# A change to a kernel

A Trainium2 kernel in raw Bass. Each change is traced through the code before it is run; then its result is given, and at the end why.

## The inputs

From the reference program:

~~~python
D_MODEL = 1024
BATCH = 1
SEQ = 512
DEPTH = 1
CTX_LEN = 256
GRID_W = 64
N_MIXERS = 2
EPS = 1e-6
N_MOD = 6
HG_EXPAND = 128
HG_HEADS = D_MODEL // HG_EXPAND
HG_DV = D_MODEL // HG_HEADS
HG_CHUNK = 64
N_HG_PROJ = 5
POOL_WINDOWS = (2, 4, 8, 16)
POOL_GROUPS = len(POOL_WINDOWS)
POOL_GDIM = D_MODEL // POOL_GROUPS
N_EXPERTS = 16
N_EXPERT_GROUPS = 4
EXPERTS_PER_GROUP = N_EXPERTS // N_EXPERT_GROUPS
TOP_K = 2
D_EXPERT = 256
DEPTH_2 = 2
CHUNK = 64
N_CONV_LAYERS = (DEPTH_2 + 1) // 2
N_GDN_LAYERS = DEPTH_2 // 2
CONV_WIDTH = 3
GDN_HEADS = 8
GDN_HEAD_DIM = D_MODEL // GDN_HEADS
GDN_QK_DIM = GDN_HEADS * GDN_HEAD_DIM
GDN_V_DIM = GDN_HEADS * GDN_HEAD_DIM
GDN_CONV_WIDTH = 4
GDN_IN_DIM = 2 * GDN_QK_DIM + 2 * GDN_V_DIM + 2 * GDN_HEADS
N_GROUPS = 8
EXPERTS_PER_GROUP_2 = 8
N_EXPERTS_2 = N_GROUPS * EXPERTS_PER_GROUP_2
D_EXPERT_2 = D_MODEL // 4
D_SHARED = D_MODEL // 2
MOE_BLOCK = 128
NORM_EPS = 1e-6
_drawn_inputs = setup_inputs
def setup_inputs(seed=0):
    out = dict(first_inputs(seed))
    for name, value in second_inputs(seed + 1).items():
        if name != "x":
            out[name + "_2"] = value
    return out
def setup_inputs(seed=0):
    import zlib
    import numpy as np
    out = dict(_drawn_inputs(seed))
    spreads = {}
    factors = {'ctx': 27.267,
     'c_ctx': 6.793,
     'hg_lb_bwd': 2.975,
     'gdn_norm_w_2': 14.11,
     'moe_group_b_2': 5.052,
     'moe_expert_b_2': 5.57,
     'hg_lb_fwd': 4.157}
    for name, (base, spread) in spreads.items():
        noise = np.random.default_rng([zlib.crc32(name.encode()), seed]).standard_normal(out[name].shape)
        drawn = base * np.exp(spread * noise) if base else spread * noise
        out[name] = __import__('jax').numpy.asarray(drawn.astype(out[name].dtype))
    for name, factor in factors.items():
        out[name] = (out[name] * factor).astype(out[name].dtype)
    return out
~~~

## The kernel

This version passes the check below. Parts that the changes do not touch are left out, as marked.

~~~python
F = 1024
NTOK = 512
NCTX = 256
EPS = 1e-6
class Dry:
    def __getattr__(self, name):
        return lambda *a, **k: self
    def __enter__(self):
        return self
    def __exit__(self, *a):
        return False
    def __gt__(self, other):
# ... lines 13 to 18 left out
    def mark(self, *label):
        self.n += 1
        if label:
            self.marks[label] = (self.sem, self.n)
        return self.sem, 1
# ... lines 24 to 27 left out
    def wait_ge(self, *marks):
        for m in marks:
            if m is not None and m[1] > self.passed.get(m[0], 0):
                self.e.wait_ge(m[0], m[1])
                self.passed[m[0]] = m[1]
# ... lines 33 to 50 left out
class Turn:
    def __init__(self, which, held):
        self.which, self.held, self.n = list(which), held, 0
    def take(self, done):
        i = self.which[self.n % len(self.which)]
        self.n += 1
        before, self.held[i] = self.held.get(i), done
        return i, before
def program(nc, I, out):
# ... lines 60 to 85 left out
    ident, ones, triS, b64 = (sb(n, [128, 128]) for n in ("ident", "ones", "triS", "b64"))
# ... lines 87 to 106 left out
    PS = ctx.enter_context(nc.psum_tensor("PS", [128, 8, 512], f32))
# ... lines 108 to 121 left out
    state = {}
    P, V, A, G = (Line(n, sem(n + "_done"), marks) for n in ("pe", "ve", "ac", "gp"))
    S = Line("sp", None, marks)
# ... lines 125 to 130 left out
    d_over = [[sem(f"d_over{j}_{i}") for i in range(n)] for j, n in enumerate((8, 8, 8))]
    def at(*label):
        m = marks.get(label)
        if m is None and not state["dry"]:
            raise KeyError(label)
        return m
    def fresh(dry):
        state.clear()
        state["dry"] = dry
        state["slots"], state["banks"], state["pairs"] = {}, {}, {}
        state["ring"] = {i: Arrive(s, marks) for i, s in enumerate(d_ring + d_more)}
# ... lines 142 to 146 left out
    def banks(*which):
        return Turn(which, state["banks"])
# ... lines 149 to 152 left out
    def bank(*label):
        return PS[:, bank_of.get(label, 0), :]
    def take(turn, *label, done=None):
        bank_of[label], before = turn.take(done or ("ev", *label))
        if before:
            P.wait_ge(at(*before))
        return PS[:, bank_of[label], :]
    def mm(o, l, r, st, sp):
        return P.e.matmul(o, l, r, start=st, stop=sp)
# ... lines 162 to 165 left out
    def tr(o, i):
        return P.e.transpose(o, i, ident[:, :])
    def act(o, i, f, *label, **kw):
        A.wait_ge(A.here())
        A.e.activation(o, i, f, **kw).then_inc(*A.mark(*label))
# ... lines 171 to 211 left out
    def load(turn, src, k, done, *label, n=2048):
        slot_of[label], before = turn.take(done)
# ... lines 214 to 223 left out
    def high(done, *label):
        pair_of[label], before = state["pairs"]["turn"].take(done)
        A.wait_ge(at("ld", *label), at(*before) if before else None)
        act(pair(*label)[0], unit(*label), ACT.Copy, "hi", *label)
# ... lines 228 to 231 left out
    def low_half(f, *label):
        hi, lo = pair(*label)
        c = slice(4 * f, 4 * f + 4)
# ... lines 235 to 285 left out
    def consts_gp():
        fill(ident[:, :], 0.0)
# ... lines 288 to 290 left out
        sel(ident[:, :], ident[:, :], [[-1, 128]], 0, 1, "ident", op=ALU.not_equal, fillv=1.0)
# ... lines 292 to 305 left out
        for o, m in zip((mbc, mbsc, idc, *levc), (mb, mbs, ident, *lev)):
            for half in (slice(0, 64), slice(64, 128)):
# ... lines 308 to 342 left out
    def mod_ac(n):
        g = n // 4
        if n % 4 == 3:
            A.wait_ge(at("ps", "mod", n), at("ps", "modt", g - 2) if g > 1 else None)
            act(mrows[g % 2], PS[:, 3, 0:256], ACT.Copy, "ev", "mod", g)
    def mod_ve(g):
        _, _, nv, bias, dest = MODS[g // 6]
        c = slice(8 * (g % 6), 8 * (g % 6) + 8)
# ... lines 351 to 367 left out
    def first_pe():
        turn = state["all"] = banks(0, 1, 2, 4, 5, 6, 7)
        b = take(turn, "cols")
        P.wait_ge(at("ident"), at("ld", "stage"))
# ... lines 372 to 407 left out
    def first_ac():
        A.wait_ge(at("ps", "cols"))
        act(cols[:, :], bank("cols"), ACT.Copy, "ev", "cols")
# ... lines 411 to 438 left out
    def value_pe():
# ... lines 440 to 442 left out
        for u in range(4):
            hi, lo = pair("v", u)
            P.wait_ge(at("hi", "v", u), at("lo", "v", u))
            for p in range(3):
                b = take(turn, "v", u, p)
                for t in (2 * p, 2 * p + 1):
                    c = slice(t * 128, (t + 1) * 128)
# ... lines 450 to 456 left out
    def value_ve():
        low("v", 0)
        for d, c0 in enumerate((LF, LB)):
# ... lines 460 to 488 left out
    def value_ac():
# ... lines 490 to 497 left out
        for k in range(8):
            act(h2[0][:, k, :], hT[:, k, :], ACT.Copy, "h2hi", k)
        for u in range(4):
            if u < 3:
                high(("ps", "v", u + 1, 2), "v", u + 1)
            for k in (2 * u, 2 * u + 1):
                A.wait_ge(at("h2", k))
                act(part(0)[:, k, :], h2[0][:, k, :].bitcast(f32), ACT.Copy, "hg2hi", k)
# ... lines 506 to 540 left out
    def half_sp(key, h, done):
        c0 = {"q": 0, 0: 2 * F, 1: 3 * F}[key] + 128 * h
        S.wait_ge(at(*done))
# ... lines 544 to 593 left out
    def scores_pe(it):
# ... lines 595 to 603 left out
        for p in range(4):
            for b in range(2):
                c = slice(p * 128 + 64 * b, p * 128 + 64 * b + 64)
# ... lines 607 to 610 left out
    def states_pe(it):
        h, d = it // 2, it % 2
        for s0 in (0, 4):
            b = take(state["body"], "kv", it, s0)
            P.wait_ge(at("ev", "kda", it), at("ev", "kdb", it))
            for x_, t in enumerate(state_order(d)[s0:s0 + 4]):
# ... lines 617 to 634 left out
    def hgrn_pe():
        state["q"], state["zl"], state["z"], state["body"] = banks(0), banks(1), banks(2), banks(*range(4, 8))
# ... lines 637 to 643 left out
        for it in range(16):
# ... lines 645 to 647 left out
            if it == 15:
                mod_turn_pe(17, state["body"])
                state["banks"][3] = ("ev", "mod", 17)
                state["all"] = banks(*ALL)
# ... lines 652 to 666 left out
    def split_ac(key, it, slot):
# ... lines 668 to 674 left out
        act(h2p[slot][0], hraw[key], ACT.Copy, "hi", *label)
# ... lines 676 to 679 left out
    def elem_ac(it):
# ... lines 681 to 694 left out
        act(T[0][:, 0:256], bank("z", it)[:, 0:256], ACT.Copy, "ev", "z", it)
        act(T[0][:, 256:768], bank("zl", it), ACT.Copy, "ev", "zl", it)
# ... lines 697 to 722 left out
    def turned_ac(it):
        A.wait_ge(at("ps", "kd", it))
        act(kdT[:, 4:6, :], tiles(bank("kdb", it)[:, 0:256]), ACT.Copy, "ev", "kdb", it)
    def output_ac(it):
        hc = slice(128 * (it // 2), 128 * (it // 2) + 128)
        A.wait_ge(at("ps", "o", it), at("zero"))
        act(og[:, :, hc], bank("o", it).rearrange("p (t c) -> p t c", c=128), ACT.Copy, "ev", "o", it)
# ... lines 730 to 821 left out
    def states_ve(it):
# ... lines 823 to 826 left out
        before = None
        for s0 in (0, 4):
            b = bank("kv", it, s0)
            V.wait_ge(at("ps", "kv", it, s0))
            some = state_order(d)[s0:s0 + 4]
            for x_, t in enumerate(some):
# ... lines 833 to 835 left out
                label = ("ev", "kv", it, s0) if x_ == len(some) - 1 else ()
# ... lines 837 to 841 left out
    def output_ve(it):
        if it % 2:
            hc = slice(128 * (it // 2), 128 * (it // 2) + 128)
# ... lines 845 to 907 left out
    def transposed2_ac(dst, name, ab_=None, full=None):
        for k in range(9):
# ... lines 910 to 912 left out
            if k:
                j = k - 1
                A.wait_ge(at("ps", name, j), at("ev", name, j) if full is not None else None)
                act(dst[0][:, j, :], full[:, j, :] if full is not None else bank(name, j), ACT.Copy, "hi", name, j)
    def row_gp(col, diag, name, *before):
        G.wait_ge(*before)
        gtt(diag.rearrange("p (k j) -> p k j", j=128), bc(ident[:, :].unsqueeze(1), 8, 128), bc(col.unsqueeze(2), 8, 128), ALU.mult, "diag", name)
# ... lines 920 to 924 left out
    def row_ac(dst, name):
        for n in range(2):
            A.wait_ge(at("ps", name, n))
            act(dst[:, n * 512:(n + 1) * 512], bank(name, n), ACT.Copy, "ev", name, n)
    latent = lambda k: (at("hg2hi", k), at("hg2lo", k))
    def gated_half_pe(a, name, u, p, turn, made):
# ... lines 931 to 933 left out
        for t in (2 * p, 2 * p + 1):
            c = slice(t * 128, (t + 1) * 128)
# ... lines 936 to 942 left out
    def gated_tiles_pe(a, name, turn, made):
        banks_ = [take(turn, name, "t", t) for t in range(2)]
        for t, u in ((0, 2), (1, 2), (0, 3), (1, 3), (2, 2), (2, 3), (3, 2), (3, 3)):
# ... lines 946 to 949 left out
            c, o = slice(t * 128, (t + 1) * 128), banks_[t][:, 256 * u - 512:256 * u - 256]
# ... lines 951 to 1006 left out
    def gate_ve():
# ... lines 1008 to 1020 left out
        for u in range(4):
# ... lines 1022 to 1025 left out
            for p in range(2):
                c = slice(256 * u, 256 * u + 256)
# ... lines 1028 to 1046 left out
    def turn_gated_ac(u):
        for k in (2 * u, 2 * u + 1):
            A.wait_ge(at("ps", "oT", k))
            act(oT[0][:, k, :], bank("oT", k), ACT.Copy, "hi", "oT", k)
# ... lines 1051 to 1070 left out
    def gate_gp():
# ... lines 1072 to 1075 left out
        for i, a in enumerate((ABS1[:, 32:48], abn[0][1], abn[1][1])):
# ... lines 1077 to 1079 left out
        for i, a in enumerate(abm):
            G.e.dma_start(a.rearrange("p (s k) -> p s k", k=8), ab_d[i].rearrange("s (p k) -> p s k", p=128),
                          allow_slow_non_contiguous=True).then_inc(*D("abp").next("ld", "abp"))
    XN, H2T = view(4096, 4, F), view(8192, 8, 512)
# ... lines 1084 to 1094 left out
    RTX = view(29768, 2048)
# ... lines 1096 to 1101 left out
    def norm_x(name, t):
        A.wait_ge(at("sq2", name, t))
        act(XN[:, t, :], x[:, t, :], ACT.Copy, "xn", name, t, scale=rs[:, 4 + t:5 + t])
# ... lines 1105 to 1187 left out
    class Moe:
        def __init__(self, i, before, NE, ab_, weights, shared, gate_col, router):
# ... lines 1190 to 1198 left out
            self.NR = 16 if i == 0 else 73
            self.place = RT0
            self.wr = wrt[:, 0:8 * self.NR].rearrange("p (k n) -> p k n", n=self.NR)
            self.hs2 = [slice(self.W * h, self.W * h + self.W) for h in range(self.G_)]
# ... lines 1203 to 1212 left out
            if i == 0:
                self.L, self.t1, self.t2 = tmp(4, 16), tmp(16), tmp(16)
# ... lines 1215 to 1225 left out
            self.bias = lbc[:, 0:self.NR]
# ... lines 1227 to 1261 left out
    def router_sp(m):
        if m.i:
            S.wait_ge(at("ps", "L", m.i - 1))
        c = 0
        for src in m.router:
            n = src.shape[1]
            S.e.dma_start(m.wr[:, :, c:c + n], src.rearrange("(p k) n -> p k n", p=128), allow_slow_non_contiguous=True).then_inc(*D(f"router{m.i}").next("router", m.i))
# ... lines 1269 to 1337 left out
    def moe_sp(m, turn):
        if m.shared:
            begin_sp(m, turn)
        else:
            moe_load(m, turn, 0, (0, 1))
            moe_load(m, turn, 1, (0, 1))
            state["slots"].update({8: m.after, 9: None, 10: None, 17: ("ps", "L", m.i), 18: ("ps", "L", m.i)})
# ... lines 1345 to 1375 left out
    def turn_pe(m, n):
        turn = state["units"]
# ... lines 1378 to 1381 left out
        i.then_inc(*P.mark("ps", "turn", m.i, n))
    def gate_up_pe(m, n, between=None):
        turn = state["units"]
        b2 = take(turn, "gu", m.i, n, 0), take(turn, "gu", m.i, n, 1)
        P.wait_ge(at("ev", "ta", m.i, n), at("ev", "tb", m.i, n))
        for w, b in enumerate(b2):
            P.wait_ge(*(at("ld", "m", m.i, n, w, h) for h in range(m.G_)))
            us = [unit("m", m.i, n, w, h) for h in range(m.G_)]
            for k in range(8):
                for h in range(m.G_):
                    i = mm(b[m.hs2[h], 0:256], XGT[n % 2][:, k, m.C * h:m.C * h + m.W], us[h][:, k, :], k == 0, k == 7)
            i.then_inc(*P.mark("ps", "gu", m.i, n, w))
            if between and w == 0:
                next(between, None)
    def hidden_pe(m, n):
        b = take(state["units"], "hid", m.i, n)
        P.wait_ge(at("ev", "gu", m.i, n, 1))
        for f in range(2):
            i = tr(b[:, f * 128:(f + 1) * 128], AA[n % 2][:, f * 128:(f + 1) * 128])
        i.then_inc(*P.mark("ps", "hid", m.i, n))
    def down_pe(m, n):
        turn = state["units"]
        b2 = take(turn, "down", m.i, n, 0), take(turn, "down", m.i, n, 1)
        P.wait_ge(at("ev", "hid", m.i, n), *(at("ld", "m", m.i, n, 2, h) for h in range(m.G_)))
        us = [unit("m", m.i, n, 2, h, k=2) for h in range(m.G_)]
        for f, b in enumerate(b2):
            for k in range(2):
                for h in range(m.G_):
                    i = mm(b[m.hs2[h], :], AT[n % 2][:, k, m.hs2[h]], us[h][:, k, f * 512:(f + 1) * 512], k == 0, k == 1)
            i.then_inc(*P.mark(*(("ps", "down", m.i, n) if f else ("ps", "down0", m.i, n))))
    def combine_pe(m, n):
        P.wait_ge(at("W", m.i, n), at("ev", "down", m.i, n, 1))
        for t in range(4):
            for f in range(2):
                b = take(state["units"], "cm", m.i, n, t, f)
                for j in range(2):
                    i = mm(b, WT[:, 128 * t:128 * t + 128], YP[j][:, 512 * f:512 * f + 512], j == 0, j == 1)
                i.then_inc(*P.mark("ps", "cm", m.i, n, t, f))
    def shared_pe(m):
        turn = state["side"]
        for p in range(2):
            for w in range(2):
                b2 = [take(turn, "sh", m.i, p, w, f) for f in range(2)]
                for h in range(2):
                    u = unit("sh", m.i, p, w, h, k=4, n=1024)
                    P.wait_ge(at("ld", "sh", m.i, p, w, h))
                    for f, b in enumerate(b2):
                        for k in range(4):
                            P.wait_ge(at("h2", m.i, 4 * h + k))
                            i = mm(b, u[:, k, f * 128:(f + 1) * 128], H2T[:, 4 * h + k, :], h + k == 0, h == 1 and k == 3)
                        if f:
                            i.then_inc(*P.mark("ps", "sh", m.i, p, w, h))
                        yield
        for t in range(4):
            for n in range(2):
                b = take(turn, "sd", m.i, t, n)
                P.wait_ge(at("ld", "sd", m.i, 0), at("ld", "sd", m.i, 1), at("ev", "sh", m.i, 1, 1, 1))
                for k in range(4):
                    i = mm(b, SHA[:, k, t * 128:(t + 1) * 128], unit("sd", m.i, k // 2, k=2)[:, k % 2, n * 512:(n + 1) * 512], k == 0, k == 3)
                i.then_inc(*P.mark("ps", "sd", m.i, t, n))
                yield
    BB = [view(o, 8, 128) for o in (24576, 23552, 23552)]
    def prep_pe(m):
        b = take(state["all"], "crow", m.i)
        P.wait_ge(at("bb", m.i), at("router", m.i))
        for k in range(8):
            i = mm(b[:, 0:m.NR], BB[m.i][:, k, :], m.wr[:, k, :], k == 0, k == 7)
        i.then_inc(*P.mark("ps", "crow", m.i))
    def prep_ve(m, step):
        if step == 0:
            V.wait_ge(at("ld", "abp"))
            cp(BB[m.i], bc(m.ab[:, 8:16].unsqueeze(2), 8, 128), "bb", m.i)
        else:
            b = bank("crow", m.i)
            V.wait_ge(at("ps", "crow", m.i))
            if m.i:
                rows_ = vec[:, m.place_b:m.place_b + 72]
                tt(m.bias[:, 0:72], b[:, 0:72], rows_, ALU.add)
                cp(m.bias[:, 72:73], b[:, 72:73], "ev", "crow", m.i)
            else:
# ... lines 1462 to 1472 stand in the diff
        M = m.M
        P.wait_ge(at("M", m.i), at("mz", m.i))
        mm(o[:, 0:5], trib[:, :], M[:, 0:5], True, False)
        mm(o[:, 1:5], onesb[:, :], M[:, 0:4], False, False)
        mm(o[:, 2:5], onesb[:, :], M[:, 0:3], False, False)
        mm(o[:, 3:5], onesb[:, :], M[:, 0:2], False, False)
        mm(o[:, 4:5], onesb[:, :], M[:, 0:1], False, True).then_inc(*P.mark("ps", "pos", m.i))
    def tokens_pe(m, name, n0, n1):
        b = take(state["units"], name, m.i, done=({"tok": "idx", "tok2": "idx2"}[name] if m.i == 0 else {"tok": "tokf", "tok2": "tokf2"}[name], m.i))
        o = b[0:m.R, 0:n1 - n0]
        op3, _, obp, obt = one_hots(m, n1 - n0)
        P.wait_ge(at("oh" + name, m.i))
        for n in range(8):
            mm(o, op3[:, n, :], obp[:, n, :], n == 0, False)
            i = mm(o, op3[:, n, :], obt[:, n, :], False, n == 7)
        i.then_inc(*P.mark("ps", name, m.i))
    def shares_pe(m, name, n):
        b = take(state["units"], name, m.i)
        op3, rows_ = share_hots(m, n)
        P.wait_ge(at("oh" + name, m.i))
        for j in range(8):
# ... lines 1494 to 1500 stand in the diff
            P.wait_ge(at("xn", m.before, t))
            for k in range(8):
                i = tr(b2[k // 4][:, (k % 4) * 128:(k % 4) * 128 + 128], XN[:, t, k * 128:(k + 1) * 128])
                if k % 4 == 3:
# ... lines 1505 to 1511 stand in the diff
        next(more, None)
        tokens_pe(m, "tok", 0, m.NS)
        for _ in range(2):
            next(more, None)
        if m.i == 0:
            row_pe(DIAG, ("row", m.i), state["side"])
        turn_pe(m, 0)
        for n in range(m.NP):
            early = int(n > 0 and side_steps(n) > 0)
            gate_up_pe(m, n, more if early else None)
            for _ in range(side_steps(n) - early):
                next(more, None)
            if m.shared and n == 0:
                shares_pe(m, "share", m.NS)
            if n:
                hidden_pe(m, n - 1)
            if m.shared is None and n + 1 < m.NP:
                turn_pe(m, n + 1)
            if n:
                down_pe(m, n - 1)
            if m.shared and n + 1 < m.NP:
                turn_pe(m, n + 1)
            if m.shared and n == m.NP - 1:
                hidden_pe(m, n)
            if m.shared and n:
                combine_pe(m, n - 1)
            if n == 1:
                tokens_pe(m, "tok2", m.NS, m.NB)
                if m.shared:
                    shares_pe(m, "share2", m.NV)
            if n == m.row_at:
                row_pe(DIAG, ("row", m.i), state["side"])
            if n == 6 and m.i == 0:
                row_pe(DIAG, "frow", state["side"])
        count = count_of(m, P)
        if m.shared is None:
            hidden_pe(m, m.NP - 1)
        down_pe(m, m.NP - 1)
        def one(n):
            turn_pe(m, n)
            if m.shared:
                combine_pe(m, n - 1)
            gate_up_pe(m, n)
            hidden_pe(m, n)
            down_pe(m, n)
        overflow(m, P, count, one)
        if m.shared:
            combine_pe(m, m.NB - 1)
    def turn_ve(m, n):
        i, b = n % 2, bank("ta", m.i, n)
        V.wait_ge(at("ps", "turn", m.i, n), at("ps", "gu", m.i, n - 2, 1) if n > 1 else None)
        for k in range(4):
            ts(XGT[i][:, k, :], b[:, k * 128:(k + 1) * 128], m.ab[:, k:k + 1], m.ab[:, 8 + k:9 + k], ALU.mult, ALU.add, "ev", "ta", m.i, n)
    def gate_up_ve(m, n):
        V.wait_ge(at("ps", "gu", m.i, n, 1), at("ev", "gu", m.i, n, 0), at("ps", "hid", m.i, n - 2) if n > 1 else None)
        tt(AA[n % 2].rearrange("s (k p) -> s k p", k=2), SG[n % 2].rearrange("s (p k) -> s k p", k=2),
           bank("gu", m.i, n, 1)[:, 0:256].rearrange("s (p k) -> s k p", k=2), ALU.mult, "ev", "gu", m.i, n, 1)
    def hidden_ve(m, n):
        V.wait_ge(at("ps", "hid", m.i, n), at("ps", "down", m.i, n - 2) if n > 1 else None)
        cp(AT[n % 2], bank("hid", m.i, n)[:, 0:256].rearrange("p (f s) -> p f s", s=128), "ev", "hid", m.i, n)
    def down_ve(m, n):
        if m.shared:
            for f in range(2):
                V.wait_ge(at("ps", "down" if f else "down0", m.i, n), at("hi", "y", m.i, n, f))
                stt(YP[1][:, 512 * f:512 * f + 512], bank("down", m.i, n, f), m.ws[:, n:n + 1], YP[0][:, 512 * f:512 * f + 512].bitcast(f32),
                    ALU.mult, ALU.subtract, "ev", "down", m.i, n, f)
            return
        V.wait_ge(at("ps", "down", m.i, n), at("y", m.i, n - 2) if n > 1 else at("ev", ("row", m.i), 1))
        for f in range(2):
            c = slice(512 * f, 512 * f + 512)
            tt(YB[n % 2][:, c], bank("down", m.i, n, f), GROW[:, c], ALU.mult, "ev", "down", m.i, n, f)
    def where_ve(m, n):
        V.wait_ge(at("ps", "cm", m.i, n - 1, 3, 1) if n else None)
        tt(WT.rearrange("p (t s) -> p t s", s=128), bc(iota[:, :].unsqueeze(1), 4, 128), bc(m.tokf[:, n, :].unsqueeze(2), 4, 128), ALU.is_equal, "W", m.i, n)
    def combine_ve(m, n, tiles=range(4)):
        for t in tiles:
            for f in range(2):
                o, b = XN[:, t, 512 * f:512 * f + 512], bank("cm", m.i, n, t, f)
                V.wait_ge(at("ps", "cm", m.i, n, t, f))
                if n:
# ... lines 1592 to 1620 left out
    def one_hots(m, n):
        op3 = RTX[:, 0:4 * m.R].bitcast(bf16).rearrange("p (t k) -> p t k", k=m.R)
        oba = RTX[:, 512:512 + 8 * n].rearrange("p (t k) -> p t k", k=n)
        obp, obt = (RTX[:, o:o + 4 * n].bitcast(bf16).rearrange("p (t k) -> p t k", k=n) for o in (768, 896))
# ... lines 1625 to 1655 left out
    def share_hots(m, n):
        op3 = RTX[:, 1024:2048].rearrange("p (t k) -> p t k", k=128)
        return op3, RTX[:, 640:640 + 8 * n].rearrange("p (t k) -> p t k", k=n)
# ... lines 1659 to 1665 left out
    def route_ve(m):
        NE, eg = m.NE, m.eg
        b3 = bank("L", m.i)[:, 0:4 * m.NR].rearrange("p (t n) -> p t n", n=m.NR)
        V.wait_ge(at("ps", "L", m.i))
        if m.i == 0:
            L = m.L
            tt(L, b3, bc(m.bias.unsqueeze(1), 4, 16), ALU.add, "ev", "L", m.i)
            V.wait_ge(at("Le"))
            ts(L, L, 1.0, None, ALU.add, None)
            recip(L, L)
            tt(m.el, L, bc(ROWV["rb"].unsqueeze(1), 4, 16), ALU.add)
# ... lines 1677 to 1699 left out
        if m.i:
            tt(m.sgate, b3[:, :, 72], bc(m.bias[:, 72:73], 4), ALU.add, "ev", "L", m.i)
# ... lines 1702 to 1707 left out
        cand = RTX[:, 1024:1024 + 8 * NE].rearrange("p (t n e) -> p t n e", n=2, e=NE)
# ... lines 1709 to 1715 left out
    def gates_of_ve(m, step):
        if m.i == 0:
            if step == 1:
                cand = RTX[:, 1024:1024 + 128].rearrange("p (t n e) -> p t n e", n=2, e=16)
                V.wait_ge(V.here())
                V.e.tensor_tensor(cand, m.oh.rearrange("p (t n) e -> p t n e", n=2), bc(m.L.unsqueeze(2), 4, 2, 16), ALU.mult).then_inc(*V.mark())
# ... lines 1722 to 1739 left out
    def more_places_ve(m, step):
        NE, NTH, NOV = m.NE, m.NTH, m.NOV
        if step == 0:
# ... lines 1743 to 1745 left out
            big = RTX[:, 1024:1024 + NE * NTH].rearrange("p (e n) -> p e n", n=NTH)
# ... lines 1747 to 1751 left out
            cand = RTX[:, 1024:1024 + 8 * NE].rearrange("p (t e) -> p t e", e=NE)
            tt(cand, m.oh, bc(m.ovs.unsqueeze(1), 8, NE), ALU.mult)
            red(f8(m.oo), cand, ALU.add)
        elif step == 1:
            pp, ee, oo, bb, ff = m.pp, m.ee, m.oo, m.bb, m.ff
            big = RTX[:, 1024:1024 + 8 * NTH].rearrange("p (e n) -> p e n", n=NTH)
# ... lines 1758 to 1773 left out
        elif step == 2:
            big = RTX[:, 0:NOV * NE].rearrange("p (j e) -> p j e", e=NE)
# ... lines 1776 to 1785 left out
    def h2T_ve(m, t):
        V.wait_ge(at("ps", "h2T", m.i, t, 0))
        cp(H2T[:, 0:4, t * 128:(t + 1) * 128], bank("h2T", m.i, t, 0).rearrange("p (k s) -> p k s", s=128), "ev", "h2T", m.i, t, 0)
# ... lines 1789 to 1807 left out
            if n:
                hidden_ve(m, n - 1)
            if m.shared is None and n + 1 < m.NP:
                turn_ve(m, n + 1)
            if n:
                down_ve(m, n - 1)
            if m.shared and n + 1 < m.NP:
                turn_ve(m, n + 1)
            if m.shared and n == m.NP - 1:
                hidden_ve(m, n)
            if m.shared and n:
                combine_ve(m, n - 1)
                where_ve(m, n)
            if n < 2:
                more_places_ve(m, n + 1)
        count = count_of(m, V)
        if m.shared is None:
            hidden_ve(m, m.NP - 1)
        down_ve(m, m.NP - 1)
        def one(n):
            turn_ve(m, n)
            if m.shared:
                combine_ve(m, n - 1)
                where_ve(m, n)
            gate_up_ve(m, n)
            hidden_ve(m, n)
            down_ve(m, n)
        overflow(m, V, count, one)
        if m.shared:
            name = f"m{m.i}"
            def post(t):
                V.wait_ge(at("sq", name, t), at("yg", m.i, t))
                stt(x[:, t, :], YG[t], rs[:, t:t + 1], x[:, t, :], ALU.mult, ALU.add, "x", name, t)
            combine_ve(m, m.NB - 1, (0, 1))
            for t in range(4):
                post(t)
                if t < 2:
                    combine_ve(m, m.NB - 1, (t + 2,))
                if t and m.i == 1:
                    norm_x_ve(name, t - 1)
            if m.i == 1:
                norm_x_ve(name, 3)
            return
        def mix(t):
            V.wait_ge(at("comb", m.i, 2 * t))
            stt(XN[:, t, :], m.ybuf[2 * t], m.w12[:, t, 0:1], x[:, t, :], ALU.mult, ALU.add)
            V.wait_ge(at("comb", m.i, 2 * t + 1))
            stt(x[:, t, :], m.ybuf[2 * t + 1], m.w12[:, t, 1:2], XN[:, t, :], ALU.mult, ALU.add, "mix", m.i, t)
        def final(t):
            V.wait_ge(at("sq", "m0", t))
            stt(x[:, t, :], x[:, t, :], rs[:, t:t + 1], FROW, ALU.mult, ALU.mult, "x", "m0", t)
        V.wait_ge(at("ev", ("row", m.i), 1), at("ev", "frow", 1))
        tiles_ve(mix, final)
    def turn_ac(m, n):
        i, b = n % 2, bank("tb", m.i, n)
        A.wait_ge(at("ps", "turn", m.i, n), at("ps", "gu", m.i, n - 2, 1) if n > 1 else None)
        for k in range(4, 8):
            act(XGT[i][:, k, :], b[:, (k - 4) * 128:(k - 3) * 128], ACT.Identity, "ev", "tb", m.i, n, scale=m.ab[:, k:k + 1], bias=m.ab[:, 8 + k:9 + k])
    def gate_up_ac(m, n):
        A.wait_ge(at("ps", "gu", m.i, n, 0), at("ev", "gu", m.i, n - 2, 1) if n > 1 else None)
        act(SG[n % 2], bank("gu", m.i, n, 0)[:, 0:256], ACT.Silu, "ev", "gu", m.i, n, 0)
    def down_ac(m, n):
        if m.shared:
            for f in range(2):
                A.wait_ge(at("ps", "down" if f else "down0", m.i, n), at("ps", "cm", m.i, n - 1, 3, 1) if n else at("ev", "share", m.i), at("ev", "share2", m.i) if n >= m.NS else None)
                act(YP[0][:, 512 * f:512 * f + 512], bank("down", m.i, n, f), ACT.Copy, "hi", "y", m.i, n, f, scale=m.ws[:, n:n + 1])
            return
        A.wait_ge(at("ev", "down", m.i, n, 1))
        A.e.dma_start(m.y_d[128 * n:128 * n + 128, :], YB[n % 2]).then_inc(*D(f"y{n % 2}").next("y", m.i, n))
    def shared_ac(m):
        for p in range(2):
            for j in range(8):
                if j == 3:
                    for f in range(2):
                        A.wait_ge(at("ps", "sh", m.i, p, 0, 1), at("ps", "gu", m.i, 0, 0))
                        act(SHA[:, 2 * p + f, :], bank("sh", m.i, p, 0, f), ACT.Silu, "ev", "sh", m.i, p, 0, f)
                yield
    def h2T_ac(m, t):
        A.wait_ge(at("xn", m.before, t))
        A.e.dma_start(xn_d[128 * t:128 * t + 128, :], XN[:, t, :]).then_inc(*D(f"xn_d{m.i}").next("xn_d", m.i))
# ... lines 1888 to 1893 stand in the diff
            act(m.L, m.L, ACT.Exp, "Le", scale=-1.0)
        else:
            A.wait_ge(at("ps", "L", m.i))
            for k in range(8):
                act(H2T[:, k, :], H2T[:, k, :], ACT.Identity, "h2", m.i, k, scale=m.ab[:, k:k + 1], bias=m.ab[:, 8 + k:9 + k])
            A.wait_ge(at("v2", m.i))
            act(m.gl, m.gl, ACT.Exp)
            act(m.sgate, m.sgate, ACT.Exp, scale=-1.0)
            act(m.v12[:, :, 1], m.v12[:, :, 1], ACT.Exp, "v2e", m.i)
        more = shared_ac(m) if m.shared else iter(())
        if m.i == 0:
            row_ac(GROW, ("row", m.i))
        turn_ac(m, 0)
        for n in range(m.NP):
            gate_up_ac(m, n)
            for _ in range(4 * (n == 0) + side_steps(n)):
                next(more, None)
            if n == m.NP - 1:
                for _ in more:
                    pass
                tables()
            if m.shared is None and n + 1 < m.NP:
                turn_ac(m, n + 1)
            if n:
                down_ac(m, n - 1)
            if m.shared and n + 1 < m.NP:
                turn_ac(m, n + 1)
            if n == m.row_at:
                row_ac(GROW, ("row", m.i))
            if n == 6 and m.i == 0:
                row_ac(FROW, "frow")
        count = count_of(m, A)
        down_ac(m, m.NP - 1)
        def one(n):
            turn_ac(m, n)
            gate_up_ac(m, n)
            tables()
            down_ac(m, n)
        overflow(m, A, count, one, D("y0"), D("y1"))
        name = f"m{m.i}"
        def first(t):
            A.wait_ge(at("ev", "cm", m.i, m.NB - 1, t, 1) if m.shared else at("mix", m.i, t))
            square(x[:, t, :] if m.i == 0 else XN[:, t, :], t, "sq", name, t)
        if m.i == 0:
            tiles_ac(name, first, lambda t: again_ac(name, t))
            return
        first(0)
        for t in range(4):
            if t < 3:
                first(t + 1)
            if m.i == 1:
                again_ac(name, t)
    def gather_gp(m, n):
        d = D(f"xg{n % 3}") if n < m.NP else state["over"][m.i][n - m.NS]
        G.wait_ge(at("idx" if n < m.NS else "idx2", m.i), at("xn_d", m.i), at("zx", m.i), at("ps", "turn", m.i, n - 3) if n > 2 else None)
        G.e.indirect_dma_start(
            out=XG[n % 3][0:m.G_ * m.C], out_offset=None, in_=xn_d,
            in_offset=bass.IndirectOffsetOnAxis(ap=m.idx[0:m.G_ * m.C, n:n + 1], axis=0),
            bounds_check=NTOK - 1, oob_is_err=False).then_inc(*d.next("xg", m.i, n))
    def moe_gp(m):
        G.wait_ge(at(*m.after))
        fill(m.M[:, 4:5], 0.0, "mz", m.i)
        for o in XG:
            fill(o, 0.0, "zx", m.i)
        if m.i == 0:
            G.wait_ge(at("sq2", m.before, 3))
            row_gp(m.gate_col, DIAG, ("row", m.i))
        for n in range(m.NP):
            gather_gp(m, n)
            if n == 5 and m.shared:
                G.wait_ge(at("sq2", m.before, 3), at("ps", "gu", m.i, 1, 1))
                row_gp(m.gate_col, DIAG, ("row", m.i))
            if n == 6 and m.i == 0:
                row_gp(colD[:, 64:72], DIAG, "frow", at("ps", ("row", m.i), 1))
        count = count_of(m, G)
        overflow(m, G, count, lambda n: gather_gp(m, n))
        if m.shared:
            fill(RTY[:, 0:1], 0.0, "passed", m.i)
            for t in range(4):
                G.wait_ge(at("ev", ("row", m.i), 1), at("ev", "cm", m.i, m.NB - 1, t, 1))
# ... lines 1974 to 1988 left out
    def weights_of(ws, mine):
        for n, w in enumerate(ws):
# ... lines 1991 to 1996 left out
    def conv_sp():
        turn = slots(0, 1, 2, 3)
        for n, (p, s) in enumerate(TODO):
# ... lines 2000 to 2003 left out
    def conv_pe():
        turn = state["all"]
        transposed2_pe(XN, "c0", turn, "m0")
        for n, (p, s) in enumerate(TODO):
# ... lines 2008 to 2010 left out
            for f, b in enumerate(b2):
                c = slice(f * 128, (f + 1) * 128)
# ... lines 2013 to 2023 left out
    def conv_ve():
        low("cv", 0)
        transposed2_ve(hc2, "c0", abn[0][0], H2T)
# ... lines 2027 to 2054 left out
    def conv_ac():
# ... lines 2056 to 2058 left out
        transposed2_ac(hc2, "c0", abn[0][0], H2T)
        for n in weights_of(CVS, lambda w: high(last_of(w), *w)):
# ... lines 2061 to 2063 left out
            for f in range(2):
                ft = 2 * p + f
                if s == 1:
                    A.wait_ge(at("ps", "cv", n, f), at("ev", "cv", n - 2, f) if p else at("lo", "c0", 7))
                    act(CG[f], bank("cv", n, f), ACT.Copy, "ev", "cv", n, f)
                elif s == 0:
                    A.wait_ge(at("ev", "cv", n, f))
                    act(y2[0][:, ft, :], YT[:, ft, :], ACT.Copy, "hi", "y2", ft)
# ... lines 2072 to 2118 left out
    HV = (slice(0, 64), slice(64, 128))
# ... lines 2120 to 2122 left out
    tok = lambda n: slice(64 * n, 64 * n + 64)
# ... lines 2124 to 2129 left out
    def gates_first_pe():
# ... lines 2131 to 2134 left out
        state["all"] = banks(3, 4, 5, 6, 7)
# ... lines 2136 to 2142 left out
    def gates_pe():
# ... lines 2144 to 2153 left out
        for x_, (m, src) in enumerate(((mf, gg), (b64, gg), (ident, beta))):
            o = b[:, 32 * x_:32 * x_ + 32].rearrange("p (t c i) -> p t c i", c=2, i=4)
            for c in range(2):
                for g, hv in enumerate(HV):
# ... lines 2158 to 2220 left out
    def weave(gates, sol, norm, units):
        E, U = gates(), units()
# ... lines 2223 to 2231 left out
        for i in range(4):
            N = norm(i + 1) if i < 3 else iter(())
            for n, _ in enumerate(sol(i)):
# ... lines 2235 to 2242 left out
    def heads_sp():
        for j, (s, h) in enumerate(GW):
# ... lines 2245 to 2277 left out
    def turned(b, src, *label):
        for n in range(8):
            for hv in HV:
                i = mm(b[hv, tok(n)], src[hv, n, :], ident[hv, hv], True, True)
        i.then_inc(*P.mark("ps", *label))
    def rows_of(name, i, s):
        T = Ts[i % 2]
        for m in range(2):
            b = take(state["sol"], name, m, i)
            for n in range(4):
                for g, hv in enumerate(HV):
                    o = mm(b[hv, n * 128:(n + 1) * 128], T[g][s][:, tok(4 * m + n)], ident[:, :], True, True)
            o.then_inc(*P.mark("ps", name, m, i))
    def sol_pe(i):
# ... lines 2292 to 2294 left out
        for b, s, label in ((bk2, 1, "kk"), (bq, 0, "qk")):
            for n in range(8):
                for g, hv in enumerate(HV):
# ... lines 2298 to 2347 left out
        for g, hv in enumerate(HV):
# ... lines 2349 to 2353 left out
    def heads_pe():
        state["pre"], state["norm"], state["sol"] = banks(0, 1), banks(2), banks(3, 4, 5, 6, 7)
        gates_first_pe()
        weave(gates_pe, sol_pe, norm_pe, units_pe)
        state["all"] = banks(*ALL)
# ... lines 2359 to 2382 left out
    def norm_ve(i):
        for g, hv in enumerate(HV):
# ... lines 2385 to 2452 left out
    def high_unit(j):
        A.wait_ge(at("ld", "gw", j), at("ps", "pre", j - 2) if j > 1 else at(*state["before gdn"][j]))
        act(gparts[j % 2][0], graw[j % 2], ACT.Copy, "hi", "gw", j)
    def units_ac():
        def taken(j):
# ... lines 2458 to 2460 left out
            if s == 3:
                A.wait_ge(at("x_d"))
                act(zT[:, h, :], bank("pre", j), ACT.Copy, "ev", "pre", j)
            else:
                if i > 1:
                    A.wait_ge(at("ps", "kr", 1, i - 2), at("ps", "vr", 1, i - 2), at("qd", 1, i - 2))
                act(tile_of(j), bank("pre", j), ACT.Copy, "tap", j, scale=gcw(3, 8 * s + h))
# ... lines 2468 to 2476 left out
    def norm_ac(i):
# ... lines 2478 to 2490 left out
        for m, (s, g) in enumerate(TILES):
# ... lines 2492 to 2505 left out
    def sol_ac(i):
# ... lines 2507 to 2510 left out
        for m in range(2):
            A.wait_ge(at("ps", "u", m, i))
            act(Uu[:, i, 4 * m:4 * m + 4, :], b3(bank("u", m, i)), ACT.Copy, "ev", "u", m, i)
        for g in range(2):
            A.wait_ge(at("ps", "nw", g, i), at("qd", 1, i))
            act(nwT[:, 4 * g + i, :], bank("nw", g, i), ACT.Copy, "ev", "nw", g, i, scale=-1.0)
# ... lines 2517 to 2522 left out
    def norm_gp(i):
# ... lines 2524 to 2530 left out
        for m, (s, g) in enumerate(TILES):
# ... lines 2532 to 2550 left out
    FH = [slice(0, 512), slice(512, 1024)]
# ... lines 2552 to 2557 left out
    def out_turn_pe(q, i, turn):
        b = take(turn, "oT2", q, i, done=("oz", q, i))
# ... lines 2560 to 2562 left out
    def out_pe(u, p):
# ... lines 2564 to 2566 left out
        for t in (2 * p, 2 * p + 1):
            c = slice(t * 128, (t + 1) * 128)
# ... lines 2569 to 2572 left out
    def chunks_pe():
        for n in range(8):
            Sn = s3(Sp[n % 2])
            if n:
                for f in range(2):
                    P.wait_ge(at("s", n, f), at("vn", n - 1, f) if n > 1 else None)
                    for j in range(2):
                        for g, hv in enumerate(HV):
                            i = mm(RA[f][hv, 128 * j:128 * j + 128], nwT[:, 4 * g + 2 * f + j, tok(n)], Sn[:, 4 * f + 2 * g + j, :], True, True)
                    i.then_inc(*P.mark("ps", "ra", n, f))
            if n < 7:
                for f in range(2):
                    P.wait_ge(at("vn", n, f) if n else None)
                    for j in range(2):
                        for g, hv in enumerate(HV):
                            i = mm(RB[f][:, g, 128 * j:128 * j + 128], kde[hv, 2 * f + j, n, :], vn_of(n, 2 * f + j)[hv], True, True)
                    i.then_inc(*P.mark("ps", "rb", n, f))
            for f in range(2):
                P.wait_ge(at("ev", "rc", n - 1, f) if n else None, at("vn", n, f) if n else None)
                for j in range(2):
                    o = RC[f][:, 128 * j:128 * j + 128]
                    if n:
                        for g, hv in enumerate(HV):
                            mm(o[hv], qdT[:, 4 * g + 2 * f + j, tok(n)], Sn[:, 4 * f + 2 * g + j, :], True, False)
                    for g, hv in enumerate(HV):
                        i = mm(o[hv], atT[hv, 2 * f + j, n, :], vn_of(n, 2 * f + j)[hv], n == 0, True)
                i.then_inc(*P.mark("ps", "rc", n, f))
        state["banks"].update({0: ("vn", 7, 0), 1: ("vn", 7, 1), 2: ("ev", "rc", 7, 0), 3: ("ev", "rc", 7, 1), 4: ("s", 7, 0), 5: ("s", 7, 0), 6: ("s", 7, 1), 7: ("s", 7, 1)})
        turn = state["all"] = banks(4, 5, 6, 7, 0, 1, 2, 3)
# ... lines 2602 to 2613 left out
        state["all"] = banks(*ALL)
# ... lines 2615 to 2623 left out
    def out_turn_ac(q, i):
        A.wait_ge(at("oz", q, i))
        act(both(OT[0], q, i), both(zT, q, i), ACT.Copy, "hi", "oT2", q, i)
# ... lines 2627 to 2674 left out
    def chunks_ac():
        state["pairs"]["turn"] = Turn((0, 1), {})
        for n in range(8):
            for f in range(2):
                A.wait_ge(at("ps", "rc", n, f))
                act(oR[:, n, 2 * f:2 * f + 2, :], RC[f][:, 0:256].rearrange("p (j d) -> p j d", d=128), ACT.Copy, "ev", "rc", n, f)
# ... lines 2681 to 2787 left out
    for engine in (sync, tensor, vector, scalar, gpsimd):
# ... lines 2789 to 2818 left out
~~~

## The check

Each version is built for the chip and then run in the instruction-level simulator with its race detector on. The run must end, and the outputs must be finite and agree with the reference within bounds. A version can fail by a data race, a semaphore race, a deadlock, NaN or inf, wrong values, a read of memory that it has not written, or a refusal by the build. The simulator fills memory that was never written with NaN and refuses most reads of bytes that still belong to an earlier tile.

## Change 1, to the kernel above

~~~diff
--- before.py
+++ after.py
@@ -1462,11 +1462,21 @@
                 cp(m.bias, b[:, 0:16], "ev", "crow", m.i)
             tt(m.wr, m.wr, bc(m.ab[:, 0:8].unsqueeze(2), 8, m.NR), ALU.mult, "wr", m.i)
     def logits_pe(m, t):
-        b = bank("L", m.i)
+        o = bank("LT", m.i)[0:m.NR, t * 128:(t + 1) * 128]
         P.wait_ge(at("ev", "h2T", m.i, t, 0), at("ev", "h2T", m.i, t, 1), at("wr", m.i))
         for k in range(8):
-            i = mm(b[:, t * m.NR:(t + 1) * m.NR], H2T[:, k, t * 128:(t + 1) * 128], m.wr[:, k, :], k == 0, k == 7)
-        return i
+            i = mm(o, m.wr[:, k, :], H2T[:, k, t * 128:(t + 1) * 128], k == 0, k == 7)
+        i.then_inc(*P.mark("ps", "LT", m.i, t))
+    def logits_turn_pe(m):
+        b = bank("L", m.i)
+        for t in range(4):
+            P.wait_ge(at("ev", "LT", m.i, t))
+            i = P.e.transpose(b[:, t * m.NR:(t + 1) * m.NR], RTX[0:m.NR, t * 128:(t + 1) * 128], ident[0:m.NR, 0:m.NR])
+        i.then_inc(*P.mark("ps", "L", m.i))
+    def logits_ac(m):
+        for t in range(4):
+            A.wait_ge(at("ps", "LT", m.i, t))
+            act(RTX[0:m.NR, t * 128:(t + 1) * 128], bank("LT", m.i)[0:m.NR, t * 128:(t + 1) * 128], ACT.Copy, "ev", "LT", m.i, t)
     def positions_pe(m):
         b = take(state["units"], "pos", m.i)
         o = b[:, 0:5 * m.NE].rearrange("p (t n) -> p t n", n=m.NE)
@@ -1494,7 +1504,8 @@
             i = mm(b[0:m.R, 0:n], op3[:, j, :], rows_[:, j, :], j == 0, j == 7)
         i.then_inc(*P.mark("ps", name, m.i))
     def moe_pe(m):
-        some, state["units"], state["side"] = banks(*range(7)), *((banks(*range(5), 7), banks(5, 6)) if m.shared else (banks(*range(6)), banks(6, 7)))
+        take(banks(6), "LT", m.i, done=("ev", "LT", m.i, 3))
+        some, state["units"], state["side"] = banks(*range(6)), *((banks(*range(5), 7), banks(5, 6)) if m.shared else (banks(*range(6)), banks(6, 7)))
         take(banks(7), "L", m.i)
         for t in range(4):
             b2 = take(some, "h2T", m.i, t, 0), take(some, "h2T", m.i, t, 1)
@@ -1505,7 +1516,8 @@
                     i.then_inc(*P.mark("ps", "h2T", m.i, t, k // 4))
             if t:
                 logits_pe(m, t - 1)
-        logits_pe(m, 3).then_inc(*P.mark("ps", "L", m.i))
+        logits_pe(m, 3)
+        logits_turn_pe(m)
         more = shared_pe(m) if m.shared else iter(())
         next(more, None)
         positions_pe(m)
@@ -1888,6 +1900,7 @@
         A.wait_ge(at("ps", "h2T", m.i, t, 1))
         act(H2T[:, 4:8, t * 128:(t + 1) * 128], bank("h2T", m.i, t, 1).rearrange("p (k s) -> p k s", s=128), ACT.Copy, "ev", "h2T", m.i, t, 1)
     def moe_ac(m):
+        logits_ac(m)
         A.wait_ge(at("ld", "abp"))
         if m.i == 0:
             A.wait_ge(at("ev", "L", m.i))
~~~

### Trace

**Step 1. The hunks, in order.**
- Hunk 1a: `logits_pe` swaps its operands. `m.wr[:, k, :]` becomes stationary and `H2T` moving. The output goes to `bank("LT", m.i)[0:m.NR, t*128:(t+1)*128]`, with a new PE mark `("ps","LT",i,t)`.
- Hunk 1b: new `logits_turn_pe` waits on `("ev","LT",i,t)`, transposes `RTX[0:NR, t*128:...]` into bank `L`, and carries the mark `("ps","L",i)`.
- Hunk 1c: new `logits_ac` waits on `("ps","LT",i,t)`, copies bank `LT` into `RTX[0:NR, 0:512]`, and marks `("ev","LT",i,t)`.
- Hunk 2: bank 6 is taken for `LT`, and `some` shrinks from `range(7)` to `range(6)`.
- Hunk 3: `logits_pe(m, 3)` loses the `L` mark, and `logits_turn_pe(m)` follows it.
- Hunk 4: `logits_ac(m)` becomes the first statement of `moe_ac`.

**Step 2. Shapes.** NR is 16 for layer 0 and 73 otherwise. The matmul computes `lhsT.T @ rhs` with lhsT [128, NR] and rhs [128, 128], giving [NR, 128], which fits `o`. Four tiles fill columns 0 to 511, one 2 KiB bank. The transposes write [128, NR] at columns `t*NR`, ending at 64 or 292, which is the layout `route_ve` reads as `[:, 0:4*m.NR]`. `ident[0:NR, 0:NR]` matches the NR input partitions. `RTX = view(29768, 2048)` has room for columns 0 to 511. The dtype that `view` returns and the dtype of `wrt` are defined in lines left out, so the legality of the swapped operands cannot be settled here.

**Step 3. Accumulation bits in bank 6.** Each tile's group starts with `k == 0` and ends with `k == 7` before the next begins. The Trainium skill, "PSUM — Partial Sum Buffer", states that a first matmul clears bits over the bank but leaves the data. Tile 1's start therefore leaves tile 0's finished sums in place, and no group is reopened. This suspicion closes.

**Step 4. Could the new waits form a cycle?** PE order in `moe_pe`: transposes for t=0; transposes t=1, `logits_pe(0)`; t=2, `logits_pe(1)`; t=3, `logits_pe(2)`; `logits_pe(3)`; `logits_turn_pe`.
`logits_pe(m, t)` waits on `at("ev","h2T",m.i,t,1)`. That mark comes from the ScalarE copy that ends `h2T_ac(m, t)`: `act(H2T[:, 4:8, ...], ..., "ev","h2T",m.i,t,1)`.
`logits_ac` blocks ScalarE on `("ps","LT",m.i,0)`. A cycle exists only if some `h2T_ac(m, t)` is issued after the start of `moe_ac`. The body of `moe_ac` is printed whole, in the diff and after it, and holds no call to `h2T_ac`.
The old code fixes the order. For layer 0, `moe_ac` waited on `("ev","L",0)`, and otherwise on `("ps","L",m.i)`. Both depend on all four `("ev","h2T",i,t,1)`, so all four `h2T_ac` calls already precede `moe_ac` on the ScalarE queue. The chain is `h2T_ac(0..3)`, then `ps LT t`, `ev LT t`, `ps L`, and it has no loop.

**Step 5. Bank takes.** `some` hands out banks 0,1 / 2,3 / 4,5 / 0,1 for t = 0..3. At t=3 the takes wait on `("ev","h2T",i,0,0)` and `("ev","h2T",i,0,1)`, which need only t=0's transposes. `take(banks(6), "LT", ...)` waits on the previous holder's release, moved to the top of `moe_pe`. In the old code PE met that wait at t=3. Whether that release depends on work later in `moe_pe` is decided in lines left out. The next taker of bank 6, from `state["side"]`, waits on `("ev","LT",i,3)`, which `logits_turn_pe` has already passed. No printed line leaves a take unsatisfied.

**Step 6. Bank 6 between PE and ScalarE.** Writers: `mm(o, ...)` for t = 0..3, all in bank 6, partitions 0 to NR-1. Reader: `act(RTX[...], bank("LT", m.i)[0:m.NR, t*128:(t+1)*128], ...)` after `A.wait_ge(at("ps","LT",m.i,t))` only.
The question is whether anything keeps the ScalarE read of tile t apart from the PE writes of a later tile.
- ScalarE enters `logits_ac` once `h2T_ac(3)` is issued. That copy needed `("ps","h2T",i,3,1)`, a PE mark placed after `logits_pe(0)` and `logits_pe(1)` in PE order. So `LT 0` and `LT 1` are already met.
- The first copy, columns 0:128, passes `A.wait_ge(A.here())` as soon as the `h2T` copy completes, and starts.
- After the t=3 transposes PE runs `logits_pe(2)`, columns 256:384, waiting only on `ev h2T 2` and `wr`.
- `logits_pe(3)`, columns 384:512, waits on `("ev","h2T",i,3,0)` and `("ev","h2T",i,3,1)`. The second is the very completion that releases ScalarE's first copy.
- `logits_pe` contains no wait on any `("ev","LT",...)`. The first such wait is in `logits_turn_pe`, after all 32 matmuls.

So the reads of tiles 0 and 1 are unordered against the writes of tiles 2 and 3, and the read of tile 2 against the write of tile 3. Partitions 0 to 15 lie in quadrant 0 for both engines; with NR = 73 quadrants 0 to 2 are shared. The Trainium skill, "PSUM — Partial Sum Buffer", states that two engines on one bank and quadrant collide even at disjoint columns, and that guarding goes by bank and quadrant, not by address. In the old code bank `L` was read only after one mark covering all four tiles. This is an unguarded bank conflict, present from layer 0.

**Step 7. The scratch `RTX[0:NR, 0:512]`.** `logits_ac` writes it before `logits_turn_pe` reads it, tile by tile, ordered by `("ev","LT",i,t)`. Among the later writers are the `one_hots` views (`RTX[:, 0:4*m.R]`, from 512 on) and `big = RTX[:, 0:NOV*NE]`. They are routing steps that follow the wait of `route_ve` on `("ps","L",i)`, attached to the last transpose; their writing lines are left out.
Among the earlier users are the previous layer's `tokens_pe` reads and `more_places_ve` accesses, which lie upstream of this layer's `ps LT` mark through PE order and `x`. For layer 0, any alias of offset 29768 in an earlier phase is in lines left out. `logits_ac` runs ahead of `A.wait_ge(at("ld","abp"))`, but it uses no `m.ab`. Nothing printed shows a fault here.

**Step 8. Bank 7.** All four transposes precede the `L` mark, and VectorE reads only after it. Columns are disjoint and nothing accumulates. One engine at a time holds the bank.

**Step 9. Weighing.** Shapes, accumulation and the wait graph hold on the printed lines. Operand legality and an early alias of `RTX` are unseen and only possible. The conflict in step 6 rests on printed lines alone: no semaphore separates ScalarE's reads of bank 6 from the later `logits_pe` writes, and one completion starts both sides together. The forecast is a data race, a PSUM bank conflict on bank 6, first met in the layer 0 mixture block.

Verdict before the run: it fails with a data race (chance of passing: 10 in 100).

### Result

The version failed with a data race.

~~~text
PsumBankConflict: PSUM bank conflict (core 0): Activation READ(PS) and the earlier PE WRITE(PS) both use PSUM bank 6, partitions 0-31, and nothing orders them: the earlier instruction is PE instruction #3562 and engine Activation is only synchronized with PE instructions through #3554.
Prior Instruction I-9903 :  PE Matmult out=[dt.float32@PS_set+3328:[[4096, 16], [1, 128]]] in=[dt.float32@arena_set+12032:[[32256, 128], [1, 128]], dt.float32@wrt_set+112:[[584, 128], [1, 16]]] start_tensor_calc=False stop_tensor_calc=True tile_size=(128, 32) tile_position=(0, 0)  update:S[pe_done]++1
Current Instruction I-30605 : ACT Activation wait:S[ac_done]>=447 out=[dt.float32@arena_set+29768:[[32256, 16], [1, 128]]] in=[dt.float32@PS_set+3072:[[4096, 16], [1, 128]], 0, 1, 0] func=ActivationFunctionType.Copy  update:S[ac_done]++1
~~~

## Trying a fix

Step 6 found it: ScalarE reads bank 6 at 3072 (tile 0), PE instruction #3562 writes 3328 (tile 2), and ScalarE knows PE only through #3554. `logits_ac` must wait for tile 3's mark; holding PE back instead would need ordering in both directions. Bank 7 has no such slip.

~~~diff
--- before.py
+++ after.py
@@ -1476,5 +1476,5 @@
     def logits_ac(m):
         for t in range(4):
-            A.wait_ge(at("ps", "LT", m.i, t))
+            A.wait_ge(at("ps", "LT", m.i, 3))
             act(RTX[0:m.NR, t * 128:(t + 1) * 128], bank("LT", m.i)[0:m.NR, t * 128:(t + 1) * 128], ACT.Copy, "ev", "LT", m.i, t)
     def positions_pe(m):
~~~

The mark of tile 3 sits on the last `logits_pe` matmul, so every bank 6 write precedes every ScalarE copy. PE reaches that mark without any `ev LT` completion, so no cycle arises, and the next taker of bank 6 already waits for `ev LT 3`. What remains is an early alias of `RTX` in left-out lines, or a fault of the small transposes with NR of 73; both seem less likely than a pass. Chance of passing: 80 in 100.

The patched version passed the check.

The run confirms that one changed wait orders ScalarE's copies after all `logits_pe` writes; the patched version was not run on a chip. It cures the fault and gives up the overlap of copies with later matmuls. Of the two directions that holding PE back needs, the wait on `ps LT t` already gives the forward one. For the other, `logits_pe(1)` waiting for `ev LT 0` would deadlock, because `h2T_ac(3)` comes first and needs later transposes.

## Why change 1 failed

The rule is in the message and in the Trainium skill, "PSUM — Partial Sum Buffer": two engines on one bank and quadrant collide even at disjoint columns. Before the change bank `L` was read only after one mark covering all four tiles.

On a chip (not run) an overlap in time raises `PSUM_COLLISION` and returns wrong reads. For tile 3, `logits_pe(3)` waits for the same `h2T` copy that releases the first copy out of bank 6, so the two can start together.

The trace in hindsight. Step 6 decided it and holds: the reported pair is among those it listed, in layer 0.

Steps 2, 5 and 7 rested on left-out lines. The build accepted the swapped operands, which settles step 2. The patched version keeps the early take of bank 6 and the `RTX[0:m.NR, ...]` scratch, so the doubts in steps 5 and 7 did not materialise in the simulator. Step 4 inferred the position of `h2T_ac` from the old waits; synchronization through #3554 agrees.

To carry over. When several matmul tiles are packed into one PSUM bank and another engine copies them out, check that each copy is ordered against every PE write into that bank and quadrant. Either the copy waits for the write, or the write waits for the copy. A wait for the tile's own columns alone does not order the copy against the later tiles.
